# A change to a kernel

A Trainium2 kernel in raw Bass. Each change is traced through the code before it is run; then its result is given, and at the end why.

## The inputs

From the reference program:

~~~python
D_MODEL = 1024
BATCH = 1
SEQ = 1024
DEPTH = 1
CHUNK = 64
N_MEM = 256
RMS_EPS = 1e-6
ATT_HEADS = 16
ATT_KV_HEADS = 2
ATT_HEAD_DIM = 64
ATT_GROUP = ATT_HEADS // ATT_KV_HEADS
ATT_DIM = ATT_HEADS * ATT_HEAD_DIM
KV_DIM = ATT_KV_HEADS * ATT_HEAD_DIM
ATT_WINDOW = 128
WIN_CHUNKS = ATT_WINDOW // CHUNK
BAND = WIN_CHUNKS * CHUNK
NEG_INF = -1e30
RWKV_HEAD = 64
RWKV_HEADS = D_MODEL // RWKV_HEAD
RWKV_DIM = RWKV_HEADS * RWKV_HEAD
LORA_W = 64
LORA_A = 64
LORA_G = 128
RWKV_SHIFT_SIZES = (RWKV_DIM, RWKV_DIM, RWKV_DIM, LORA_W, LORA_A, LORA_G)
RWKV_SHIFT_DIM = 3 * RWKV_DIM + LORA_W + LORA_A + LORA_G
GN_EPS = 64e-5
IN_SIZES = (ATT_DIM, KV_DIM, KV_DIM, RWKV_SHIFT_DIM, D_MODEL, D_MODEL)
D_IN = ATT_DIM + 2 * KV_DIM + RWKV_SHIFT_DIM + 2 * D_MODEL
X_HEADS = 4
X_HEAD_DIM = D_MODEL // X_HEADS
D_FF = 2816
kernel_name = 'hybrid_swa_sinks_rwkv7_macaron_block'
~~~

The reference program's inputs, by name, type and shape:

~~~text
x: float32 [1, 1024, 1024]
mem: float32 [1, 256, 1024]
ffn1_norm: float32 [1, 1024]
ffn1_w_gate: float32 [1, 1024, 2816]
ffn1_w_up: float32 [1, 1024, 2816]
ffn1_w_down: float32 [1, 2816, 1024]
mix_norm: float32 [1, 1024]
w_in: float32 [1, 1024, 6656]
attn_sinks: float32 [1, 16]
rwkv_mu: float32 [1, 3328]
rwkv_w0: float32 [1, 1024]
rwkv_w2: float32 [1, 64, 1024]
rwkv_a0: float32 [1, 1024]
rwkv_a2: float32 [1, 64, 1024]
rwkv_g2: float32 [1, 128, 1024]
rwkv_k_k: float32 [1, 1024]
rwkv_k_a: float32 [1, 1024]
rwkv_r_k: float32 [1, 16, 64]
rwkv_ln_w: float32 [1, 1024]
rwkv_ln_b: float32 [1, 1024]
w_out: float32 [1, 1024, 1024]
cross_norm: float32 [1, 1024]
mem_norm: float32 [1, 1024]
w_cq: float32 [1, 1024, 1024]
w_ckv: float32 [1, 1024, 2048]
w_co: float32 [1, 1024, 1024]
ffn2_norm: float32 [1, 1024]
ffn2_w_gate: float32 [1, 1024, 2816]
ffn2_w_up: float32 [1, 1024, 2816]
ffn2_w_down: float32 [1, 2816, 1024]
final_norm: float32 [1024]
~~~

## The kernel

This version passes the check below. Parts that the changes do not touch are left out, as marked.

~~~python
import concourse.bass as bass
from concourse import mybir
from contextlib import ExitStack
import numpy as np
F32 = mybir.dt.float32
F32R = mybir.dt.float32r
ACT = mybir.ActivationFunctionType
ALU = mybir.AluOpType
AX = mybir.AxisListType
ds = bass.ds
P = 128
SBUF_WORDS = 53200
D = 1024
KT = D // P
T = 1024
HALF = 512
NF = 2816 // P
CH = 64
KEEP_WORDS = 2 * (CH + T) + (T // CH) * P + 2 * T
# ... lines 20 to 49 left out
    where, at = {}, 0
# ... lines 51 to 54 left out
def build(nc, d, out, x_spill, m_spill, h_spill, a_spill, mem_spill):
    table, where = constants()
    ctx = ExitStack()
    with ctx:
        def sem(name):
            return ctx.enter_context(nc.semaphore(name))
        BASE = table.shape[1] + NPAR * KT + 2 + 16 + 2 * 16 + 8 + KT * T + KEEP_WORDS
        arena = ctx.enter_context(nc.sbuf_tensor("arena", [P, BASE], F32))
        opened = []
        work = [None]
        bank = ctx.enter_context(nc.psum_tensor("bank", [P, 8, 512], F32))
        half_parts = [ctx.enter_context(nc.sbuf_tensor(f"half_{part}", [P, KT, HALF], F32R)) for part in PARTS]
        half_panels = [ctx.enter_context(nc.sbuf_tensor(f"panels_{part}", [P, 2, KT, P], F32R)) for part in PARTS]
        FREE = SBUF_WORDS - BASE - 2 * KT * HALF - 2 * 2 * KT * P
        class Region:
            def __init__(self, at):
                self.at = at
            def __call__(self, *dims):
# ... lines 73 to 78 left out
                assert self.at <= BASE + FREE, self.at
# ... lines 80 to 92 left out
        xT = keep(KT, T)
# ... lines 94 to 96 left out
        def open_work(scope):
            work[0] = scope.enter_context(nc.sbuf_tensor(f"work{len(opened)}", [P, FREE], F32))
# ... lines 99 to 106 left out
        class Norm:
# ... lines 108 to 112 left out
            def __init__(self, src, scratch, name, width, dst=None, parts=None, bk=6, acc=None, rows=None,
# ... lines 114 to 117 left out
                self.sq = sq if rows is not None or spots is not None else [scratch(width), scratch(width)]
                self.acc = scratch(width) if acc is None else acc
# ... lines 120 to 122 left out
                Norm.splits += parts is not None
                Norm.square_sums += rows is None
# ... lines 125 to 127 left out
            def value(self, kt):
                return self.sq[kt % len(self.sq)] if self.dst is None else self.dst[:, kt]
            def square(self, act, kt):
                if self.spots is not None:
# ... lines 132 to 137 left out
            def add_square(self, dve, j):
# ... lines 139 to 141 left out
                if self.spots is not None:
# ... lines 143 to 170 left out
            def pool_low(self, pool, tiles=range(0, KT, 2)):
                if self.parts:
                    for kt in tiles:
                        self.subtract_low(pool, nc.gpsimd, kt)
            def subtract_low(self, eng, ops, kt):
                eng.wait_ge(self.high, KT * self.s0 + kt + 1)
                for (high, at, n), (low, _, _) in zip(self.pieces(0), self.pieces(1)):
                    last = ops.tensor_tensor(low[:, kt], self.value(kt)[:, at:at + n], high[:, kt].bitcast(F32),
                                             ALU.subtract)
                last.then_inc(self.low[kt % 2], 1)
# ... lines 181 to 200 left out
            def dve_average(self, dve):
                nb = self.blocks
                if self.rows is None:
# ... lines 204 to 223 left out
            def dve_scale(self, dve, tiles=range(KT)):
                for kt in tiles:
                    if self.parts and kt >= 2 and self.dst is None:
                        self.wait(dve, kt - 2)
                    self.scale_tile(dve, kt)
                    if self.parts and kt > 0 and (kt % 2 == 0 or self.dst is not None):
                        self.subtract_low(dve, nc.vector, kt - 1)
                if self.parts and tiles[-1] == KT - 1:
                    self.subtract_low(dve, nc.vector, KT - 1)
# ... lines 233 to 258 left out
        x_view = x_spill.rearrange("p (k t) -> p k t", t=T)
        s_kept_x = [sem(f"x_kept{n}") for n in range(2)]
        def ffn(done, w_gate, w_up, w_down, norm_name, nrm=None):
            scope = ExitStack()
            RING, STEPS, DOWN_RING, ACT_RING, LATE = 3, 2 * NF, 8, 10, 6
            PRE = 2 * done
            def sem(name):
                ffn_used[done].append(ffn_sems[done].enter_context(nc.semaphore(f"{name}{done}")))
                return ffn_used[done][-1]
            def two_parts(name, *dims):
                return [scope.enter_context(nc.sbuf_tensor(f"{name}_{part}{done}", [P, *dims], F32R))
                        for part in ("high", "low")]
            work[0] = scope.enter_context(nc.sbuf_tensor(f"ffn_work{done}", [P, 4 * HALF], F32))
            region = Region(BASE)
            raw = [Region(RAW0)(KT, 2, 2 * P), Region(xT_at)(KT, 2, 2 * P)]
            s_one = Region(S_ONE)(KT // 2, 2, P)
            post = [region(HALF) for _ in range(3)]
# ... lines 276 to 282 left out
            panel = [raw[0].rearrange("p a b c -> p (a b c)")[:, i * T:(i + 1) * T] for i in range(4)]
# ... lines 284 to 299 left out
            if front:
                flat_tiles = [work[0][:, i * D:(i + 1) * D] for i in range(2)] + [s_one.rearrange("p a b c -> p (a b c)")]
                tiles = [t.rearrange("p (a b) -> p a b", b=P) for t in flat_tiles]
                tiles += [raw[0][:, :, e, P:2 * P] for e in range(2)]
# ... lines 304 to 327 left out
            def block_of(g, name):
                if g < 2:
                    return raw_block(raw[0], MOVED[name] if g else name)
                return raw_block(raw[(g + 1) % 2], name)
# ... lines 332 to 413 left out
            with nc.Block() as block:
                @block.sync
                def _(sp):
                    def load_group(g):
                        for e, src in enumerate((wg, wu)):
                            sp.dma_start(raw[(g + 1) % 2][:, :, e], src[:, :, g * 2 * P:(g + 1) * 2 * P]).then_inc(
                                s_raw[(g + 1) % 2], 16)
                    def load_block(name, sem_loaded):
                        kh, fh = int(name[2]) - 1, int(name[1]) - 1
                        at, to = 2 * P + fh * P, raw_part(raw[0], MOVED[name])
# ... lines 424 to 439 left out
                    def load_rows():
# ... lines 441 to 445 left out
                        def first_weights(i):
                            kts, fh = ((slice(0, 4), 0), (slice(4, KT), 0), (slice(0, KT), 1))[i]
                            for e, src in enumerate((wg, wu)):
                                sp.dma_start(raw[0][:, kts, e, fh * P:(fh + 1) * P],
# ... lines 450 to 530 left out
                def _(pool):
                    def subtract_low(q, src):
                        pool.wait_ge(s_high, lowered(q))
                        high, low = slot(0, q), slot(1, q)
                        nc.gpsimd.tensor_tensor(low, src, high.bitcast(F32), ALU.subtract).then_inc(s_low, 1)
# ... lines 536 to 546 left out
                    for q in range(1 if front else PRE, NQ0):
                        subtract_low(q, block_of(0, FIRST_PANELS[q]))
                        if front and q == 3:
                            nrm[1].pool_root(pool)
                    for g in range(1, GROUPS):
                        for k, name in enumerate(ORDER):
                            subtract_low(panel_index(g, k), weight_of(g, name))
# ... lines 554 to 562 left out
                def _(pe):
                    mm = nc.tensor.matmul
                    def turn_tile(t):
                        pe.wait_ge(s_tile[t % 5], 16 * (t // 5 + 1))
                        for j in range(2):
                            b = TILE_BANKS[t][j]
                            before = {3: 0, 4: 1, 5: 4, 6: 2, 7: 5}.get(t)
                            if before is not None:
# ... lines 571 to 703 left out
                def _(act):
# ... lines 705 to 856 left out
                def _(dve):
# ... lines 858 to 1027 left out
            scope.close()
            return nxt
        ffn_sems, ffn_used = [ExitStack(), ExitStack()], [[], []]
        w_in = panels(d["w_in"])
        mix_norm = ffn(0, d["w_gate1"], d["w_up1"], d["w_down1"], "ffn1_norm")
        class Space:
            def __init__(self, t, at=0):
                self.t, self.at = t, at
            def __call__(self, *dims):
                n = int(np.prod(dims))
                assert self.at + n <= self.t.shape[1], (self.at, n, self.t.shape)
                v = self.t[:, self.at:self.at + n]
                self.at += n
                if len(dims) == 2:
                    v = v.rearrange("p (a b) -> p a b", a=dims[0])
                elif len(dims) == 3:
                    v = v.rearrange("p (a b c) -> p a b c", a=dims[0], b=dims[1])
                return v
        THREE = ((0, 0), (0, 1), (1, 0))
        kept = Space(arena[:, area_at:BASE])
        hA, pw = half_parts, half_panels
        kd = kept(2, CH + T)
        v_win = kept(T // CH, P)
        uT = kept(T)
        ugT = kept(T)
        kT, v_all, vT_mem = (kept.t[:, at:at + 2 * D].rearrange("p (a b) -> p a b", b=b)
                             for at, b in ((0, NMEM), (2 * (CH + T), D), (2 * (CH + T) + 2 * D, NMEM)))
        w_out, wkv = panels(d["w_out"]), panels(d["w_ckv"])
        shared_sems, shared_used = ExitStack(), []
        def shared():
            own = ExitStack()
            def sem(name):
                shared_used.append(shared_sems.enter_context(nc.semaphore(name)))
                return shared_used[-1]
            hB = [own.enter_context(nc.sbuf_tensor(f"mix_h2_{part}", [P, KT, HALF], F32R)) for part in PARTS]
            third = [own.enter_context(nc.sbuf_tensor(f"third_panel_{part}", [P, KT, P], F32R)) for part in PARTS]
            mem_parts = [own.enter_context(nc.sbuf_tensor(f"mem_{part}", [P, KT, NMEM], F32R)) for part in PARTS]
            space = Space(own.enter_context(nc.sbuf_tensor(
                "shared_work", [P, FREE - 2 * KT * HALF - 2 * KT * NMEM - 2 * KT * P], F32)))
# ... lines 1067 to 1069 left out
            nrm.sq = [space(HALF) for _ in range(2)]
            panel = [space(KT, P) for _ in range(3)]
            vT = space(CH + T)
            raw = space(2, T + 1)
            diff = space(T)
            mem_rows, mem_sq = [space(D) for _ in range(MT)], diff
            mem_sum, mem_mean, mem_root = space(MT), space(MT), space(MT)
            s_pan = [sem(f"shared_panel_loaded{j}") for j in range(3)]
# ... lines 1078 to 1098 left out
            with nc.Block() as block:
                @block.sync
                def _(sp):
                    def load(i):
                        if i >= 3:
                            sp.wait_ge(s_plow, i - 2)
                        name = ROUNDED[i]
                        if name in ("ak0", "ak1"):
                            at = COLS["ak"] + int(name[2]) * CH
                            for e in range(2):
                                sp.dma_start(panel[i % 3][:, :, e * CH:(e + 1) * CH],
                                             w_in[:, :, at:at + CH]).then_inc(s_pan[i % 3], 16)
                            return
                        at = COLS[name]
                        sp.dma_start(panel[i % 3][:], w_in[:, :, at:at + P]).then_inc(s_pan[i % 3], 16)
                    load(0)
                    for t in range(MT):
                        sp.dma_start(mem_rows[t], d["mem"][t * P:(t + 1) * P, :]).then_inc(s_mem, 16)
                    load(1)
                    load(2)
# ... lines 1119 to 1121 left out
                    load(3)
# ... lines 1123 to 1127 left out
                    load(4)
# ... lines 1129 to 1134 left out
                def _(pool):
# ... lines 1136 to 1141 left out
                    nc.gpsimd.memset(raw[:, :, 0:1], 0.0).then_inc(s_pad, 1)
# ... lines 1143 to 1150 left out
                def _(pe):
# ... lines 1152 to 1198 left out
                def _(act):
                    def round_panel(i):
                        act.wait_ge(s_pan[i % 3], LOADED[i])
# ... lines 1202 to 1213 left out
                    dst = [raw[:, 0, 1:], raw[:, 1, 1:], vT[:, CH:], kd[:, 0, CH:], kd[:, 1, CH:]]
# ... lines 1215 to 1242 left out
                def _(dve):
                    def gate_inputs():
                        dve.wait_ge(s_pad, 3)
                        for j, dst in enumerate([uT, ugT]):
                            dve.wait_ge(s_stored, 1 + j)
                            nc.vector.tensor_sub(diff[:], raw[:, j, 0:T], raw[:, j, 1:T + 1]).then_inc(s_mix, 1)
                            dve.wait_ge(s_mix, 2 * j + 1)
                            nc.vector.scalar_tensor_tensor(out=dst[:], in0=diff[:], scalar=par_u[:, j:j + 1],
                                                           in1=raw[:, j, 1:T + 1], op0=ALU.mult,
# ... lines 1252 to 1265 left out
                        nc.vector.scalar_tensor_tensor(out=mem_parts[1][:, kt], in0=mem_bank(kt),
                                                       scalar=gain("mem_norm", kt),
                                                       in1=mem_parts[0][:, kt].bitcast(F32), op0=ALU.mult,
                                                       op1=ALU.subtract).then_inc(s_mlow, 1)
                    for g in range(4):
                        dve.wait_ge(s_vt, g + 1)
                        nc.vector.tensor_copy(v_win[:, 4 * g:4 * g + 4, :].rearrange("p a b -> p (a b)"),
                                              bank[:, V_BANK[g], :]).then_inc(s_vw, 1)
                    dve.wait_ge(s_vw, 4)
            own.close()
# ... lines 1276 to 1281 stand in the diff
            a2 = Space(own.enter_context(nc.sbuf_tensor("mix_work", [P, FREE], F32)))
            ITER = 2 * PAIRS
            PROJ = ["k", "r", "v", "q", "ga", "gb"]
            NP = len(PROJ)
            UNITS = ITER * NP
            KV, OUT = UNITS, UNITS + 2 * KT
            ALL = OUT + 2
            mem_in = [hA[w][:, 0:KT // 2].rearrange("p a b -> p (a b)").rearrange("p (a b) -> p a b", b=NMEM)
                      for w in range(2)]
            def points(i):
                if i < ITER - 1:
                    return [NP * (i + 1) + j for j in range(NP - 1)]
                if i == ITER - 1:
                    return [None] + [KV + j for j in range(NP - 2)]
                if i == ITER:
                    return [KV + NP - 1 + j for j in range(NP - 1)]
                return [OUT - 2, OUT - 1]
            def inside(i):
                if i < ITER - 1:
                    return [NP * (i + 2) - 1]
                return [KV + NP - 2] if i == ITER - 1 else list(range(OUT - 6, OUT - 2))
            def stored(i, odd):
                return max(u for u in points(i) if u is not None and u % 2 == odd) + 1
            PIECES = (2, 3, 0, 1)
            DIFFS_FIRST = (ITER - 1,)
            raw = [a(KT, P) for _ in range(2)]
            prob, prob_t = a(NC, P), a(NC, P)
            base, before = ([a(NC, P) for _ in range(2)] for _ in range(2))
            assert a.at == KT * T
            scaled = a2(NC, 2, CH)
            g_out, oa, bonus = ([a2(HALF) for _ in range(2)] for _ in range(3))
            ar = [a2(NC, 3, CH) for _ in range(2)]
            zraw, zsave = a2(3, HALF + 1), a2(3, PAIRS)
            q_t, ga_t, gb_t = a2(HALF), a2(HALF), a2(HALF)
            lora = a2(2, P)
            km, rm, vm, kp = a2(HALF), a2(HALF), a2(HALF), a2(HALF)
            mixed = [km, rm, vm]
            ld, cum, pin = a2(HALF), a2(HALF), a2(HALF)
            kk, av, t1, t2, g_raw = a2(HALF), a2(HALF), a2(HALF), a2(HALF), a2(HALF)
            b_tok, k_tok, v_tok = ([a2(NC, CH) for _ in range(2)] for _ in range(3))
            state = a2(PAIRS, 2, CH)
            p1, sa = a2(CH), a2(CH)
            y_sb, yc, ysq = a2(HALF), a2(HALF), a2(HALF)
            mrg = [a2(HALF) for _ in range(2)]
            keep_row, alibi = a2(HALF), a2(P)
            mx, es, den = a2(NC), a2(NC), a2(NC)
            root_in, root, minus_half = a2(4, 2), a2(4, 2), a2(4, 2)
            half = a2(3, PAIRS)
            spread = a2(4, 2, CH)
# ... lines 1331 to 1337 left out
            x_st, z_st = by_chunk(flat(prob_t)[:, 0:HALF]), by_chunk(work[:, HALF:T])
            pend = [a2(NC) for _ in range(2)]
            n_st, n_raw = [by_chunk(work[:, 0:HALF]), by_chunk(flat(prob_t)[:, HALF:T])], by_chunk(t2)
            pex, pinv = ld, cum
            sems = {}
            def S(name):
                if name not in sems:
                    sems[name] = mix_sems.enter_context(nc.semaphore(name))
                return sems[name]
# ... lines 1347 to 1376 left out
            with nc.Block() as block:
                @block.sync
                def _(sp):
                    def load(unit):
                        if unit >= ALL:
                            return
                        if unit >= 4:
                            sp.wait_ge(S("panel_low"), unit - 3)
                        if unit < KV:
                            src = w_in[:, :, col(unit):col(unit) + P]
                        elif unit < OUT:
                            src = wkv[:, :, (unit - KV) * P:(unit - KV + 1) * P]
                        else:
                            src = w_out[:, :, (unit - OUT) * P:(unit - OUT + 1) * P]
                        sp.dma_start(raw[unit % 2][:], src).then_inc(s_raw[unit % 2], 16)
                    def load_piece(q):
                        if q < 2:
                            sp.wait_ge(S("xt_added"), 2 * len(LEVELS) * ITER)
                        else:
                            sp.wait_ge(S("piece_low"), q - 1)
                        for j in range(2):
                            sp.wait_ge(s_mw[j], 16 * (PAIRS // 2))
                        k = 2 * PIECES[q]
# ... lines 1400 to 1405 stand in the diff
                            sp.wait_ge(S("lora_ready"), 2 * i)
                        sp.dma_start(lora[0:CH, 0, :], d["w2"][:, at:at + P]).then_inc(s_lora, 16)
                        sp.dma_start(lora[CH:P, 0, :], d["a2"][:, at:at + P]).then_inc(s_lora, 16)
                        sp.dma_start(lora[:, 1, :], d["g2"][:, at:at + P]).then_inc(s_lora, 16)
                    def write_merged(b):
                        sp.wait_ge(S("merged_ready"), b + 1)
                        at = b % PAIRS * T + b // PAIRS * HALF
                        sp.dma_start(m_spill[:, at:at + HALF], mrg[b % 2][:]).then_inc(s_mw[b % 2], 16)
                    def load_second_half():
                        sp.wait_ge(S("proj_ready"), NP * PAIRS)
# ... lines 1416 to 1422 left out
                            sp.dma_start(mem_in[w].rearrange("p a b -> p (a b)").bitcast(F32), mem_spill[w]).then_inc(
                                s_memin, 16)
                    load(2)
                    load(3)
                    load_lora(0)
                    for used in shared_used:
                        sp.sem_clear(used)
                    for unit in range(4, NP + 2):
                        load(unit)
                    for i in range(ITER + 2):
# ... lines 1433 to 1438 stand in the diff
                            load_piece(3)
                        if i + 1 < ITER:
                            load_lora(i + 1)
                        for j in range(3, NP + 2):
                            load(NP * (i + 1) + j)
                        if i == PAIRS - 2:
                            load_second_half()
                        if i == ITER - 2:
                            load_mem()
                        if i > 1:
                            write_merged(i - 2)
                @block.gpsimd
                def _(pool):
                    G = nc.gpsimd
                    def subtract_panel(unit):
                        pool.wait_ge(S("panel_high"), unit - 1)
                        pool.wait_ge(S("panel_low"), unit - 2)
# ... lines 1456 to 1462 stand in the diff
                        if live:
                            pool.wait_ge(S("proj_stored"), NP * i + 3)
                            if i < PAIRS:
                                G.tensor_copy(zsave[:, :, p:p + 1], zraw[:, :, HALF:HALF + 1]).then_inc(
                                    S("edge_copied"), 1)
                            else:
                                G.tensor_copy(zraw[:, :, 0:1], zsave[:, :, p:p + 1]).then_inc(S("edge_copied"), 1)
                            pool.wait_ge(S("edge_copied"), i + 1)
                            if i > 0:
                                pool.wait_ge(S("rk_ready"), i)
                                pool.wait_ge(S("bonus_used"), i)
                                pool.wait_ge(S("v_tok_ready"), i)
                            for j in range(3):
                                G.tensor_tensor(mixed[j][:], zraw[:, j, 0:HALF], zraw[:, j, 1:1 + HALF],
# ... lines 1477 to 1527 left out
                    for i in range(ITER + 2):
# ... lines 1529 to 1531 left out
                        if i == ITER - 1:
                            subtract_panel(KV + 5)
# ... lines 1534 to 1537 left out
                def _(pe):
# ... lines 1539 to 1543 left out
                    def project(unit, first=0, end=TERMS):
# ... lines 1545 to 1548 left out
                        for term in range(first, end):
# ... lines 1550 to 1552 left out
                            if unit == KV and term == 0:
                                pe.wait_ge(s_memin, 32)
                            dst, src = bank[:, unit % 2, :], hA[hp][:, kt]
                            if unit >= KV:
# ... lines 1557 to 1574 left out
                    def prepare(i):
# ... lines 1576 to 1578 left out
                        units = points(i)
                        def point(j):
                            if j < len(units) and units[j] is not None:
# ... lines 1582 to 1586 left out
                        if live:
                            pe.wait_ge(S("proj_stored"), NP * i + 4)
                            for n in range(NC):
                                at = (window + n) * CH
                                last = heads(two(F2)[:, n, :], q_t[:, n * CH:(n + 1) * CH], kd[:, g, at:at + P])
                            last.then_inc(S("att_scores_ready"), 1)
# ... lines 1593 to 1644 left out
                        if live:
                            seen("prob_t_stored")
                            seen("rk_ready")
# ... lines 1648 to 1656 left out
                    def solve(i):
# ... lines 1658 to 1683 left out
                        def score_slot(s):
                            every = range(NC)
                            if s == 0:
                                seen("rows_ready", 4, 4)
                                seen("oa_ready")
# ... lines 1689 to 1708 left out
                            elif s == 6:
                                seen("n_stored")
                                seen("n_copied")
                                by_heads(F0, lambda n: vm[:, n * CH:(n + 1) * CH], lambda n: c("stack_ident"),
# ... lines 1713 to 1819 left out
                def _(act):
                    A = nc.scalar.activation
                    def round_panel(unit):
                        act.wait_ge(s_raw[unit % 2], 16 * (unit // 2))
                        act.wait_ge(S("proj_ready"), unit - 1)
                        A(pw[0][:, unit % 2], raw[unit % 2], ACT.Copy).then_inc(S("panel_high"), 1)
# ... lines 1826 to 1830 left out
                    def store(unit):
# ... lines 1832 to 1834 left out
                        if unit >= KV:
                            m = unit - KV
                            ins = A(kT[:, m] if m < KT else vT_mem[:, m - KT], src[:, 0:NMEM], ACT.Copy)
                        elif j < 3:
                            if i > 0:
                                act.wait_ge(S("mixed"), 3 * i)
                            ins = A(zraw[:, j, 1:1 + HALF], src, ACT.Copy)
                        elif j == 3:
                            if i > 0:
                                act.wait_ge(S("att_scores_ready"), i)
                            ins = A(q_t[:], src, ACT.Copy)
                        else:
                            if i > 0:
                                act.wait_ge(S("oa_ready") if j == 4 else S("g_gated"), i)
                            ins = A((ga_t, gb_t)[j - 4][:], src, ACT.Tanh, scale=0.5)
                        ins.then_inc(S("proj_stored"), 1)
                    def prepare(i):
# ... lines 1852 to 1857 left out
                        def next_unit(j):
                            if j < len(points(i)) and points(i)[j] is not None:
                                store(points(i)[j])
                                round_panel(points(i)[j] + 2)
# ... lines 1862 to 1864 left out
                        if live:
# ... lines 1866 to 1872 left out
                            seen("mixed", 3, 1)
                            A(t1[:], km[:], ACT.Square, scale=par_of("k_k", p)).then_inc(S("kk_squared"), 1)
                            A(kk[:], km[:], ACT.Copy, scale=par_of("k_k", p)).then_inc(S("kk_unscaled"), 1)
# ... lines 1876 to 1959 left out
                def _(dve):
# ... lines 1961 to 1968 left out
                    def prepare(i):
# ... lines 1970 to 1976 left out
                        def mix(j, mu):
                            seen("diff_ready", 3, j + 1)
                            V.scalar_tensor_tensor(out=mixed[j][:], in0=mixed[j][:], scalar=par_of(mu, p),
                                                   in1=zraw[:, j, 1:1 + HALF], op0=ALU.mult,
                                                   op1=ALU.add).then_inc(S("mixed"), 1)
# ... lines 1982 to 1993 left out
                        if live:
                            made = mark(V.tensor_scalar(alibi[:], c("dist"), c("neg_slope")[:, p:p + 1], None, ALU.mult))
                            seen("att_scores_ready")
# ... lines 1997 to 2028 left out
                            seen("mixed", 3, 3)
                            kp_made = mark(V.scalar_tensor_tensor(out=kp[:], in0=t2[:], scalar=1.0, in1=km[:],
# ... lines 2031 to 2033 left out
                            else:
                                lower_panel(KV + 2)
# ... lines 2036 to 2038 left out
                            V.tensor_tensor(k_ch, by_chunk(kp), by_chunk(pinv), ALU.mult).then_inc(
                                S("rows_ready"), 1)
                            if i < ITER - 1:
                                spread_kk()
                            V.tensor_tensor(cur[:, :, 1, :], by_chunk(rm), by_chunk(pin), ALU.mult).then_inc(
                                S("rows_ready"), 1)
                            V.scalar_tensor_tensor(out=t1[:], in0=rm[:], scalar=par_of("r_k", p), in1=kp[:],
                                                   op0=ALU.mult, op1=ALU.mult).then_inc(S("rk_ready"), 1)
# ... lines 2047 to 2050 left out
                            kk_made = mark(V.tensor_tensor(kk[:], bank[:, F1, :], kk[:], ALU.mult))
                            after(kk_made)
                            made = mark(V.scalar_tensor_tensor(out=t2[:], in0=av[:], scalar=1.0, in1=kk[:],
                                                               op0=ALU.add, op1=ALU.mult))
                            seen("exclusive_ready")
                            V.scalar_tensor_tensor(out=cur[:, :, 0, :], in0=by_chunk(kk), scalar=-1.0,
                                                   in1=by_chunk(pex), op0=ALU.mult, op1=ALU.mult).then_inc(
                                                       S("rows_ready"), 1)
                            after(made)
                            V.scalar_tensor_tensor(out=b_ch, in0=by_chunk(t2), scalar=0.5, in1=by_chunk(pinv),
# ... lines 2061 to 2074 stand in the diff
                        if out:
                            pb = b2 % PAIRS
                            seen_out("var_scale_ready")
                            seen_out("yc_stored")
                            made = mark(V.tensor_tensor(yc[:], bank[:, Y, :], yc[:], ALU.mult))
                            after(made)
                            seen_out("bonus_ready_ln")
                            made = mark(V.scalar_tensor_tensor(out=yc[:], in0=yc[:], scalar=par_of("ln_w", pb),
                                                               in1=bonus[b2 % 2][:], op0=ALU.mult, op1=ALU.add))
                            after(made)
# ... lines 2085 to 2089 left out
                        if live:
                            seen("att_out_ready")
                            if out:
                                seen_out("merged_ready")
                            V.scalar_tensor_tensor(out=oa[i % 2][:], in0=ga_t[:], scalar=1.0, in1=bank[:, F0, :],
                                                   op0=ALU.add, op1=ALU.mult).then_inc(S("oa_ready"), 1)
                            dve.wait_ge(S("proj_stored"), NP * i + 6)
                            seen("g_stored")
                            V.scalar_tensor_tensor(out=g_out[i % 2][:], in0=gb_t[:], scalar=1.0, in1=g_raw[:],
                                                   op0=ALU.add, op1=ALU.mult).then_inc(S("g_gated"), 1)
# ... lines 2100 to 2105 stand in the diff
                        dve.wait_ge(S("panel_high"), unit - 1)
                        dve.wait_ge(S("panel_low"), unit - 2)
                        V.tensor_tensor(pw[1][:, unit % 2], raw[unit % 2], pw[0][:, unit % 2].bitcast(F32),
                                        ALU.subtract).then_inc(S("panel_low"), 1)
                    def lower_piece(q):
                        dve.wait_ge(S("piece_high"), q + 1)
                        dve.wait_ge(S("piece_low"), q)
                        k = 2 * PIECES[q]
                        V.tensor_tensor(hA[1][:, k:k + 2], staged[q % 2], hA[0][:, k:k + 2].bitcast(F32),
                                        ALU.subtract).then_inc(S("piece_low"), 1)
# ... lines 2116 to 2176 left out
                    V.tensor_copy(by_chunk(keep_row), over_chunks(c("keep"))).then_inc(s_zero, 1)
                    dve.wait_ge(s_zero, 4)
                    dve.wait_ge(S("halves_ready"), 3)
                    for i in range(ITER + 2):
                        prepare(i)
                        if i <= ITER:
                            solve(i)
                    dve.wait_ge(S("piece_low"), 4)
            own.close()
            return list(sems.values()), s_mw
        mixer_sems, s_mw = mixer()
        def cross():
            scope = ExitStack()
            own_words = FREE - 2 * KT * HALF
            work[0] = scope.enter_context(nc.sbuf_tensor("cross_work", [P, own_words], F32))
            hB = [scope.enter_context(nc.sbuf_tensor(f"cross_h2_{part}", [P, KT, HALF], F32R)) for part in PARTS]
            src = [[hA[w], hB[w]] for w in range(2)]
            r = Region(BASE)
            oT = r(KT, T)
            raw = [r(KT, P) for _ in range(2)]
            vh, mx, den = r(MT, NMEM), r(8), r(8)
            rn = Region(r.at)
            prob, prob_t = r(8, NMEM), r(MT, T)
            assert r.at <= BASE + own_words
            qh = vT_mem.rearrange("p a b -> p (a b)").rearrange("p (a b) -> p a b", b=T)
            nx = [Norm(xT[:, :, n * HALF:(n + 1) * HALF], rn, "cross_norm", HALF, parts=[[src[0][n]], [src[1][n]]], bk=7)
                  for n in range(2)]
# ... lines 2204 to 2210 stand in the diff
            Q, CO, HEADS_READY = 2 * KT, 2 * KT + 2 * XH, 2 * KT + 2 * XH
            def flat(t):
                return t.rearrange("p a b -> p (a b)")
            def half(t, kt, n):
                return t[:, kt, n * HALF:(n + 1) * HALF]
            def panel_view(k):
                if k < Q:
                    return w_out[:, :, k % KT * P:(k % KT + 1) * P]
                if k < CO:
                    return wq[:, :, (k - Q) * P:(k - Q + 1) * P]
                o = k - CO if k < CO + KT else k - CO - KT + 2
                return w_co[:, :, o * P:(o + 1) * P]
            def load(sp, k):
                if k >= 4:
                    sp.wait_ge(s_wlow, k - 3)
                sp.dma_start(raw[k % 2][:], panel_view(k)).then_inc(s_pan[k % 2], 16)
            def round_high(act, slot, k, pair):
                act.wait_ge(s_pan[slot], pair * 16)
                act.wait_ge(s_ready, k - 1)
                nc.scalar.activation(pw[0][:, slot], raw[slot][:], ACT.Copy).then_inc(s_whigh, 1)
            def subtract_low(eng, slot, k, ops=nc.gpsimd):
                eng.wait_ge(s_whigh, k - 1)
                ops.tensor_tensor(pw[1][:, slot], raw[slot][:], pw[0][:, slot].bitcast(F32),
                                        ALU.subtract).then_inc(s_wlow, 1)
# ... lines 2235 to 2249 left out
            UNITS = [(0, 0), (0, 1), (1, 0), (1, 1)] + [(o, n) for n in range(2) for o in range(2, KT)]
# ... lines 2251 to 2262 left out
                dve.wait_ge(s_ready, k)
                nc.vector.tensor_tensor(half(xT, o, n), bank[:, bk, :], half(xT, o, n), ALU.add).then_inc(s_padd, 1)
            with nc.Block() as block:
                @block.sync
                def _(sp):
                    x_view = x_spill.rearrange("p (k t) -> p k t", t=T)
                    m_view = m_spill.rearrange("p (k t) -> p k t", t=T)
                    def load_x(n, j):
                        sp.dma_start(xT[:, 4 * j:4 * j + 4, n * HALF:(n + 1) * HALF],
                                     x_view[:, 4 * j:4 * j + 4, n * HALF:(n + 1) * HALF]).then_inc(s_x[2 * n + j], 16)
# ... lines 2273 to 2281 stand in the diff
                    load_merged(0)
                    for used in mixer_sems:
                        sp.sem_clear(used)
                    load(sp, 4)
                    load_merged(1)
                    load(sp, 5)
                    load_x(1, 0)
                    load(sp, 6)
                    load_x(1, 1)
                    for k in range(7, Q + 2):
                        load(sp, k)
                    with sp.Fori(1, XH) as i:
                        for t in range(2):
                            sp.wait_ge(s_wlow, i * 2 + (Q + t - 3))
                            sp.dma_start(raw[t][:], wq[:, :, t * P:][:, :, ds(i * NMEM, P)]).then_inc(s_pan[t], 16)
                    for k in range(CO, CO + 4):
                        load(sp, k)
# ... lines 2299 to 2301 left out
                    for k in range(CO + 4, CO + KT + 4):
                        load(sp, k)
# ... lines 2304 to 2310 left out
                    for k in range(CO + KT + 4, FFN_PANEL):
                        load(sp, k)
# ... lines 2313 to 2315 left out
                def _(pe):
# ... lines 2317 to 2451 left out
                def _(pool):
# ... lines 2453 to 2455 left out
                    for k in range(2, Q + 2):
                        if k == KT + 2:
                            nx[0].pool_root(pool)
                        if 4 <= k < KT + 2:
                            for _ in range(2 if k < 6 else 1):
# ... lines 2461 to 2466 left out
                    with pool.Fori(1, XH + 1) as i:
                        for t in range(2):
                            subtract_low(pool, t, i * 2 + (Q + t))
# ... lines 2470 to 2474 left out
                def _(act):
# ... lines 2476 to 2507 left out
                    for k in range(2, Q + 2):
# ... lines 2509 to 2511 left out
                        if 4 <= k < KT + 2:
                            for _ in range(2 if k < 6 else 1):
# ... lines 2514 to 2554 left out
                def _(dve):
# ... lines 2556 to 2568 left out
                        link(V.tensor_reduce(den[:], prob[:], AX.X, ALU.add))
                        link(V.reciprocal(den[:], den[:]))
                        V.tensor_tensor(prob[:], prob[:], den[:].unsqueeze(2).broadcast_to([P, 8, NMEM]),
                                        ALU.mult).then_inc(s_norm, 1)
                    def store_out(i, first_bank):
                        for t in range(2):
                            dve.wait_ge(s_o, i * 2 + (t + 1))
                            b = first_bank + 2 * t
                            V.tensor_scalar(flat(oT[:, ds(i * 2 + t, 1), :]), flat(bank[:, b:b + 2, :]),
                                            1.0, None, ALU.mult).then_inc(s_os, 1)
# ... lines 2579 to 2588 stand in the diff
                            nx[0].add_square(dve, KT - 1)
                        elif k == KT:
                            nx[0].dve_spread(dve)
                        elif KT + 1 <= k < KT + 5:
                            nx[0].dve_scale(dve, range(2 * (k - KT - 1), 2 * (k - KT)))
                    nx[1].add_square(dve, KT - 1)
                    nx[1].dve_spread(dve)
                    nx[1].dve_scale(dve)
                    with dve.Fori(0, LAST) as i:
                        softmax(i)
# ... lines 2599 to 2601 left out
                    for u in range(CLOSE):
# ... lines 2603 to 2606 left out
                        if k < FFN_PANEL:
                            subtract_low(dve, k % 2, k, V)
# ... lines 2609 to 2620 left out
                                nf[1].add_square(dve, i)
                        if KT < u <= KT + 4:
                            dve.wait_ge(s_kept_x[0], 32)
                            nf[0].dve_scale(dve, range(2 * (u - KT - 1), 2 * (u - KT)))
                        if u > KT:
                            nf[1].add_square(dve, u - KT + 2)
                    dve.wait_ge(s_padd, Q + 2 * KT)
                    nf[0].wait(dve, KT - 2)
                    nf[0].wait(dve, KT - 1)
            scope.close()
            return nf
        shared_sems.close()
        nf = cross()
        mix_sems.close()
        ffn(1, d["w_gate2"], d["w_up2"], d["w_down2"], "ffn2_norm", nf)
        ffn_sems[1].close()
def kernel(**inputs):
    import concourse.bacc as _bacc
    from concourse.bass_utils import run_bass_kernel_spmd as _run
    def col(v):
        return np.ascontiguousarray(np.reshape(v, (-1, P)).T)
    g = {k: np.asarray(v) for k, v in inputs.items()}
    mu = g["rwkv_mu"][0]
    vec = {"ffn1_norm": g["ffn1_norm"][0], "mix_norm": g["mix_norm"][0], "cross_norm": g["cross_norm"][0],
           "mem_norm": g["mem_norm"][0], "ffn2_norm": g["ffn2_norm"][0], "final_norm": g["final_norm"],
           "mu_r": mu[0:D], "mu_k": mu[D:2 * D], "mu_v": mu[2 * D:3 * D], "w0": g["rwkv_w0"][0],
# ... lines 2647 to 2649 left out
    arrays = {
# ... lines 2651 to 2654 left out
        "w_in": g["w_in"][0], "w2": g["rwkv_w2"][0], "a2": g["rwkv_a2"][0], "g2": g["rwkv_g2"][0],
        "w_out": g["w_out"][0], "w_cq": g["w_cq"][0], "w_ckv": g["w_ckv"][0], "w_co": g["w_co"][0],
# ... lines 2657 to 2662 left out
    out = nc.dram_tensor("out", (T, D), F32, kind="ExternalOutput").ap()
    x_spill = nc.dram_tensor("x_spill", (P, KT * T), F32, kind="Internal").ap()
    m_spill = nc.dram_tensor("m_spill", (P, KT * T), F32, kind="Internal").ap()
# ... lines 2666 to 2670 left out
    return r.results[0]["out"].reshape(1, T, D)
~~~

## The check

Each version is built for the chip and then run in the instruction-level simulator with its race detector on. The run must end, and the outputs must be finite and agree with the reference within bounds. A version can fail by a data race, a semaphore race, a deadlock, NaN or inf, wrong values, a read of memory that it has not written, or a refusal by the build. The simulator fills memory that was never written with NaN and refuses most reads of bytes that still belong to an earlier tile. The race detector takes semaphore waits and drains, with what follows from them, as order. Queue order serves between TensorE's matmuls and transposes, except in the row-tile case below; on another engine it does not order a compute instruction's write after an earlier compute instruction's read, whatever the distance. It also counts as data races, when nothing orders them, two engines on one PSUM bank and 32-partition quadrant, reads included; two matmuls from different row tiles of one tiling mode into one bank and quadrant; and two Pool instructions in which different Q7 cores both read or both write the same 16 partitions, the cores being counted from each operand's start partition. A wait on an engine's compute instruction covers its earlier compute instructions. Most reads of SBUF or PSUM bytes last written under another tensor's name are refused, padding included.

## Change 1, to the kernel above

~~~diff
--- before.py
+++ after.py
@@ -1276,6 +1276,7 @@
         shared()
         ffn_sems[0].close()
         mix_sems = ExitStack()
+        s_cross_panel = [sem(f"cross_panel_loaded{j}") for j in range(2)]
         def mixer():
             own = ExitStack()
             a = Space(xT.rearrange("p a b -> p (a b)"))
@@ -1400,6 +1401,10 @@
                         sp.dma_start(staged[q % 2],
                                      m_spill.rearrange("p (k t) -> p k t", t=T)[:, k:k + 2, 0:HALF]).then_inc(
                                          s_piece[q % 2], 16)
+                    def load_out(o):
+                        at = KT * T + (o - 2) * KT * P
+                        sp.dma_start(a2.t[:, at:at + KT * P].rearrange("p (a b) -> p a b", a=KT),
+                                     w_out[:, :, o * P:(o + 1) * P]).then_inc(s_cross_panel[o % 2], 16)
                     def load_lora(i):
                         at = i % PAIRS * P
                         if i > 0:
@@ -1433,6 +1438,12 @@
                         if i == ITER:
                             load_piece(0)
                             load_piece(1)
+                            sp.wait_ge(S("att_scores_ready"), ITER)
+                            sp.wait_ge(S("oa_ready"), ITER)
+                            sp.wait_ge(S("g_gated"), ITER)
+                            sp.wait_ge(S("mixed"), 3 * ITER)
+                            load_out(2)
+                            load_out(3)
                         load(NP * (i + 1) + 2)
                         if i > ITER:
                             load_piece(2)
@@ -1456,7 +1467,7 @@
                         G.tensor_tensor(pw[1][:, unit % 2], raw[unit % 2], pw[0][:, unit % 2].bitcast(F32),
                                         ALU.subtract).then_inc(S("panel_low"), 1)
                     def next_panel(i, j):
-                        if i != ITER - 1 and j < len(points(i)) and points(i)[j] is not None:
+                        if i not in (ITER - 1, ITER) and j < len(points(i)) and points(i)[j] is not None:
                             subtract_panel(points(i)[j] + 2)
                     def prepare(i):
                         p, live, out = i % PAIRS, i < ITER, i > 1
@@ -2061,14 +2072,21 @@
                                                    op0=ALU.mult, op1=ALU.mult).then_inc(S("rows_ready"), 1)
                         if i == ITER - 1:
                             lower_panel(KV + 3)
+                        if i == ITER:
+                            lower_panel(KV + 7)
+                            lower_panel(KV + 8)
                         if out:
                             if not live:
                                 store_var()
+                            if i == ITER:
+                                lower_panel(KV + 9)
                             seen_out("var_rooted")
                             V.tensor_copy(spread, root[:].unsqueeze(3).broadcast_to([P, 4, 2, CH])).then_inc(
                                 S("var_spread"), 1)
                         if i == ITER - 1:
                             lower_panel(KV + 4)
+                        if i == ITER:
+                            lower_panel(KV + 10)
                         if i > ITER:
                             lower_piece(2)
                             lower_panel(OUT + 1)
@@ -2100,6 +2118,8 @@
                             seen("bonus_ready")
                             V.tensor_tensor(bonus[i % 2][:], bank[:, F2, :], vm[:], ALU.mult).then_inc(
                                 S("bonus_used"), 1)
+                        if i == ITER:
+                            lower_panel(KV + 11)
                         if i > ITER:
                             lower_piece(3)
                     def lower_panel(unit):
@@ -2204,7 +2224,7 @@
             s_vtr, s_vst = sem("mem_v_transposed"), sem("mem_v_stored")
             s_merged = [sem(f"merged_reloaded{j}") for j in range(2)]
             s_x = [sem(f"x_reloaded{j}") for j in range(4)]
-            s_pan = [sem(f"cross_panel_loaded{j}") for j in range(2)]
+            s_pan = s_cross_panel
             s_whigh, s_wlow, s_ready = sem("cross_panel_high"), sem("cross_panel_low"), sem("panel_products_ready")
             s_shigh, s_slow, s_padd = sem("source_high"), sem("source_low"), sem("project_added")
             w_co, wq = panels(d["w_co"]), panels(d["w_cq"])
@@ -2273,9 +2293,7 @@
                     def load_merged(j):
                         sp.dma_start(oT[:, 4 * j:4 * j + 4, HALF:T],
                                      m_view[:, 4 * j:4 * j + 4, HALF:T]).then_inc(s_merged[j], 16)
-                    load(sp, 2)
                     load_x(0, 0)
-                    load(sp, 3)
                     load_x(0, 1)
                     for j in range(2):
                         sp.wait_ge(s_mw[j], 16 * PAIRS)
@@ -2579,10 +2597,13 @@
                     dve.sem_inc(s_os, 2)
                     for k in range(Q):
                         n, o = divmod(k, KT)
+                        if k == 0:
+                            subtract_low(dve, k % 2, k + 2, V)
                         if o % 4 == 0:
                             dve.wait_ge(s_x[2 * n + o // 4], 16)
                         add_out(dve, n, o, k % 4, k + 1)
-                        subtract_low(dve, k % 2, k + 2, V)
+                        if k > 0:
+                            subtract_low(dve, k % 2, k + 2, V)
                         if 2 <= o:
                             nx[n].add_square(dve, o - 1)
                         if k == KT - 1:
~~~

### Trace

1. The hunks, in order.
 - (a) `s_cross_panel`, two semaphores, is made by the outer `sem` before `mixer()`.
 - (b) `load_out(o)` sends w_out columns o*P to `a2.t` words KT*T + (o-2)*1024, incrementing `s_cross_panel[o % 2]` by 16.
 - (c) At i == ITER, sync gains four waits, `load_out(2)` and `load_out(3)`.
 - (d) Pool's `next_panel` drops i == ITER.
 - (e) DVE gains `lower_panel(KV+7)` to `lower_panel(KV+11)` at i == ITER.
 - (f) In cross, `s_pan = s_cross_panel`.
 - (g) Sync loses `load(sp, 2)` and `load(sp, 3)`.
 - (h) DVE performs the k = 0 subtraction before `add_out`.

2. Which bytes does (b) overwrite? NC is 8 and PAIRS is 8.
 - `scaled` is 1024 words, to 1024. The six `g_out, oa, bonus` tiles reach 4096. Two `ar` of 1536 reach 7168.
 - `zraw` is 3*513 = 1539, to 8707. `zsave` is 24, to 8731. `q_t` reaches 9243, `ga_t` 9755, `gb_t` 10267.
 - The loads cover 8192 to 9216 and 9216 to 10240. They hit the last two words of `zraw` row 1, row 2 of `zraw`, `zsave`, `q_t`, `ga_t` and nearly all of `gb_t`.

3. Is each of those dead when the DMA is issued? ITER = 16.
 - The last reader of `q_t` is the scores matmul group, which ends in `last.then_inc(S("att_scores_ready"), 1)`; the wait for 16 covers it, since matmuls complete in program order.
 - `ga_t` is last read by the instruction incrementing `oa_ready`, and `gb_t` by the one incrementing `g_gated`; both are waited to 16.
 - `zraw` is read by Pool's differences and then by DVE's `mix`, which waits `diff_ready`. `S("mixed")` at 48 follows all three in iteration 15.
 - `zsave` is read by `G.tensor_copy(zraw[:, :, 0:1], zsave...)`, which Pool waits for through `edge_copied` before the differences, so `mixed` covers it too.
 - `store` writes these tiles only for units below KV, all of which precede those readers. The printed lines show no later user, so the overwrite is ordered.

4. Can the four waits block sync? They stand after `load_piece(0)`, which waits `xt_added` at 2*len(LEVELS)*ITER, counted in `solve` through i = 15. The four counts come from prepare(15), ahead of that on the same engines. They add no new cycle.

5. Are panels handed over exactly once?
 - `points(16)` is KV+NP-1+j for j = 0 to 4, which is KV+5 to KV+9. Pool formerly lowered those plus 2: KV+7 to KV+11.
 - DVE now lowers 7, 8, 9, 10, 11 in ascending order. `inside(16)` is KV+10 to KV+13, whose successors start at KV+12. There is neither a gap nor a duplicate.
 - `lower_panel` waits `panel_high` at unit-1 and `panel_low` at unit-2, the same values as Pool. The increment chain stays ordered across the two engines: KV+7 waits for the low of KV+6, and KV+12 waits for that of KV+11.
 - The operands are SBUF for DVE, with an F32R output as before, so they are legal.

6. Could DVE stall on those panels? ACT rounds unit u after `proj_ready` u-1, that is, after the products of u-2. For KV+7 this needs the products of KV+5, whose low half Pool prepares at i = 15 with `subtract_panel(KV + 5)`. For KV+9 it needs the products of KV+7, whose low half DVE makes earlier in this same iteration. The exact places of the points among PE's and ACT's variance steps are left out, so whether `store_var` behind KV+8 delays something needed by ACT cannot be read. The printed order shows no cycle.

7. Do the semaphore counts in cross agree? Unit 2 increments slot 0 once and unit 3 slot 1 once, 16 each, replacing the removed loads. `round_high` waits `pair * 16`. Later `load(sp, 4)` waits `s_wlow` at 1 before overwriting slot 0. The new semaphores belong to neither `sems` nor `shared_used`, so `for used in mixer_sems: sp.sem_clear(used)` leaves them alone. The DMA may still be in flight at the block's end, but the full 16 is waited for before the read.

8. The k = 0 reorder (h): `subtract_low(dve, 0, 2, V)` waits `s_whigh` at 1. That comes from ACT rounding panel 2 after `s_pan[0]` reaches 16 and `s_ready` reaches 1. PE's first products use `pw` slot 0, prepared in the mixer as OUT. They need no `add_out` first, since `add_out` itself waits for `s_ready`. Nothing in the printed lines makes the reordering circular.

9. Do the addresses and the data match? In cross, `r = Region(BASE)`, `oT = r(KT, T)` takes 8192 words, and `raw` takes 8192 to 9216 and 9216 to 10240. `mix_work` was opened after `shared()` closed its own tensors, and `cross_work` is the first tensor opened after the mixer closes its own. With stack allocation both start at the same byte. `panel_view(2)` and `panel_view(3)` are columns 2 and 3 of `w_out`, so the contents are right.

10. Under which name are the bytes written and read? The writer is the DMA into `a2.t`, which is `own.enter_context(nc.sbuf_tensor("mix_work", [P, FREE], F32))`. The reader is `nc.scalar.activation(pw[0][:, slot], raw[slot][:], ACT.Copy)` in cross. Its `raw` comes from `Region(BASE)` after `work[0] = scope.enter_context(nc.sbuf_tensor("cross_work", ...))`. The body of `Region.__call__` is left out, but `assert r.at <= BASE + own_words` bounds that region by the new tensor, and offsets from BASE upward lie outside `arena`, whose width is BASE. So the view is one of `cross_work`.

11. Does anything rewrite those bytes under `cross_work` first? `load(sp, 2)` and `load(sp, 3)` did so and are gone. The next writer of slot 0 is `load(sp, 4)`, which waits for `s_wlow` 1, an increment that itself follows the read. So ACT's k = 2 rounding reads bytes last written under `mix_work`, and the check refuses that. The other handovers between stages printed here (`pw`, `hA`, `xT`, `kept`) live in tensors that stay open across the stages; this one does not.

12. Weighing: buffer lifetimes, panel counts and semaphore values close. The unseen placement in step 6 is only a small deadlock risk. The tensor-name mismatch occurs on every schedule, at the first panel rounding of cross. The forecast is that the simulator stops there, on a read of bytes that still belong to the closed `mix_work`.

Verdict before the run: it reads memory that it has not written, or goes out of bounds (chance of passing: 9 in 100).

### Result

The version read memory that it had not written, or went out of bounds.

~~~text
RuntimeError: Attempt to read data for sbuf tensor cross_work (id: 24) accessed memory that's potentially conflicting with
  - mix_work (line 1283, 
~~~

## Trying a fix

Steps 10 and 11 found this fault: `load_out` writes panels 2 and 3 as `mix_work` (line 1283 in the message), and ACT's first rounding in cross likely makes the refused read as `cross_work` (id 24). The message is cut after that line number.

~~~diff
--- before.py
+++ after.py
@@ -1278,8 +1278,11 @@
         mix_sems = ExitStack()
         s_cross_panel = [sem(f"cross_panel_loaded{j}") for j in range(2)]
+        panel_room = ExitStack()
+        out_panels = panel_room.enter_context(nc.sbuf_tensor("out_panels", [P, 2 * KT * P], F32))
         def mixer():
             own = ExitStack()
             a = Space(xT.rearrange("p a b -> p (a b)"))
-            a2 = Space(own.enter_context(nc.sbuf_tensor("mix_work", [P, FREE], F32)))
+            a2 = Space(own.enter_context(nc.sbuf_tensor("mix_work", [P, FREE - 2 * KT * P], F32)))
+            panel_space = Space(out_panels)
             ITER = 2 * PAIRS
             PROJ = ["k", "r", "v", "q", "ga", "gb"]
@@ -1314,7 +1317,7 @@
             ar = [a2(NC, 3, CH) for _ in range(2)]
             zraw, zsave = a2(3, HALF + 1), a2(3, PAIRS)
-            q_t, ga_t, gb_t = a2(HALF), a2(HALF), a2(HALF)
+            q_t, ga_t, gb_t = panel_space(HALF), panel_space(HALF), panel_space(HALF)
             lora = a2(2, P)
-            km, rm, vm, kp = a2(HALF), a2(HALF), a2(HALF), a2(HALF)
+            km, rm, vm, kp = a2(HALF), panel_space(HALF), a2(HALF), a2(HALF)
             mixed = [km, rm, vm]
             ld, cum, pin = a2(HALF), a2(HALF), a2(HALF)
@@ -1403,6 +1406,6 @@
                                          s_piece[q % 2], 16)
                     def load_out(o):
-                        at = KT * T + (o - 2) * KT * P
-                        sp.dma_start(a2.t[:, at:at + KT * P].rearrange("p (a b) -> p a b", a=KT),
+                        at = (o - 2) * KT * P
+                        sp.dma_start(out_panels[:, at:at + KT * P].rearrange("p (a b) -> p a b", a=KT),
                                      w_out[:, :, o * P:(o + 1) * P]).then_inc(s_cross_panel[o % 2], 16)
                     def load_lora(i):
@@ -1442,4 +1445,5 @@
                             sp.wait_ge(S("oa_ready"), ITER)
                             sp.wait_ge(S("g_gated"), ITER)
+                            sp.wait_ge(S("bonus_used"), ITER)
                             sp.wait_ge(S("mixed"), 3 * ITER)
                             load_out(2)
@@ -2208,5 +2212,5 @@
         def cross():
             scope = ExitStack()
-            own_words = FREE - 2 * KT * HALF
+            own_words = FREE - 2 * KT * HALF - 2 * KT * P
             work[0] = scope.enter_context(nc.sbuf_tensor("cross_work", [P, own_words], F32))
             hB = [scope.enter_context(nc.sbuf_tensor(f"cross_h2_{part}", [P, KT, HALF], F32R)) for part in PARTS]
@@ -2214,5 +2218,6 @@
             r = Region(BASE)
             oT = r(KT, T)
-            raw = [r(KT, P) for _ in range(2)]
+            panel_space = Space(out_panels)
+            raw = [panel_space(KT, P) for _ in range(2)]
             vh, mx, den = r(MT, NMEM), r(8), r(8)
             rn = Region(r.at)
@@ -2653,4 +2658,5 @@
         shared_sems.close()
         nf = cross()
+        panel_room.close()
         mix_sems.close()
         ffn(1, d["w_gate2"], d["w_up2"], d["w_down2"], "ffn2_norm", nf)
~~~

`out_panels` stays open through both stages, so the early DMA and the rounding use one name. Its 2048 words hold `q_t`, `ga_t`, `gb_t` and `rm` exactly, so the space totals are unchanged. `rm` is last read by DVE before `bonus_used`, now waited to 16. Later tiles keep their addresses. The risks are a left-out view that assumes the old places, a left-out reader of `rm`, and a race hidden until now; they weigh moderately. Chance of passing: 80 in 100.

The patched version passed the check.

The run confirms the cure under the check; the patched version was not run on a chip. Writer and reader share `out_panels`, and both early loads stay. "Later tiles keep their addresses" holds from `vm` on, given stack allocation; `lora` and `km` move by 512 words. That nothing left out reads `rm` later was a guess. Of the tiles that the `mixed` wait counts or guards, only `rm` is now overwritten, and DVE's later `bonus_used` covers its mixing too, so the `mixed` wait could likely go; no hunk was tested alone.

## Why change 1 failed

The deciding rule is the check's: most reads of SBUF or PSUM bytes last written under another tensor's name are refused, this one included. Before the change, `load(sp, 2)` and `load(sp, 3)` protected these reads, since they wrote `raw` under `cross_work` itself.

Only the checker objects, as far as the code shows: both tensors likely start at the same byte, and ACT waits for 16 on `s_pan`, which by the Trainium skill's DMA page means all data landed. Not run on a chip.

The trace in hindsight. The forecast was right, and for the real cause. Steps 10 and 11 decided it, and both hold. Step 9 took stack allocation as a premise; the message confirms an overlap, not the exact start. Steps 4 and 6 leaned on left-out parts of `solve` and of the PE and ACT streams. Step 10 inferred the body of `Region`, which the message bears out by naming `cross_work`. The patched version keeps the moved panel subtractions and the reordered k = 0 step, so the deadlock doubt of step 6 is settled for the simulator.

To carry over. When a load is hoisted into an earlier stage whose scope closes before the reader runs, check that destination and reader use one tensor that stays open across both, besides matching addresses and semaphore counts.
